# A change to a kernel

A Trainium2 kernel in raw Bass. Each change is traced through the code before it is run; then its result is given, and at the end why.

## The inputs

From the reference program:

~~~python
D_MODEL = 2048
BATCH = 1
SEQ = 256
DEPTH = 1
DEC_BATCH = 1
DEC_SEQ = 64
PAST_LEN = 128
CHUNK = 64
Q_BLOCK = 128
D_FF = 5632
SSM_WIDTH = D_MODEL // 2
SSM_GROUP = 16
SSM_GROUPS = SSM_WIDTH // SSM_GROUP
SSM_STATE = 64
MLA_HEADS = 16
QK_NOPE = 128
QK_ROPE = 64
V_DIM = 128
Q_LORA = 768
KV_LORA = 512
ROPE_THETA = 10000.0
MEM_TOKENS = 256
MEM_HEADS = 4
MEM_HEAD_DIM = 128
MEM_WIDTH = MEM_HEADS * MEM_HEAD_DIM
N_BRANCHES = 3
IN_SPLITS = (SSM_WIDTH,
             SSM_WIDTH + Q_LORA,
             SSM_WIDTH + Q_LORA + KV_LORA,
             SSM_WIDTH + Q_LORA + KV_LORA + QK_ROPE,
             SSM_WIDTH + Q_LORA + KV_LORA + QK_ROPE + MEM_WIDTH)
IN_COLS = IN_SPLITS[-1] + N_BRANCHES * D_MODEL
RMS_EPS = 1e-6
NEG_INF = -1e30
MLA_SCALE = (QK_NOPE + QK_ROPE) ** -0.5
MEM_SCALE = MEM_HEAD_DIM ** -0.5
kernel_name = "chunk_causal_s5_mla_memory_hybrid_step"
~~~

The reference program's inputs, by name, type and shape:

~~~text
x_prompt: float32 [1, 256, 2048]
x_sample: float32 [1, 64, 2048]
cache_kv_latent: float32 [1, 1, 128, 512]
cache_k_rope: float32 [1, 1, 128, 64]
cache_mem_k: float32 [1, 1, 256, 4, 128]
cache_mem_v: float32 [1, 1, 256, 4, 128]
state_ssm_re: float32 [1, 1, 64, 64]
state_ssm_im: float32 [1, 1, 64, 64]
mem_prompt: float32 [1, 256, 2048]
ffn1_norm: float32 [1, 2048]
ffn1_w_gate: float32 [1, 2048, 5632]
ffn1_w_up: float32 [1, 2048, 5632]
ffn1_w_down: float32 [1, 5632, 2048]
mix_norm: float32 [1, 2048]
w_in: float32 [1, 2048, 9024]
q_norm: float32 [1, 768]
w_uq: float32 [1, 768, 3072]
kv_norm: float32 [1, 512]
w_uk: float32 [1, 512, 2048]
w_uv: float32 [1, 512, 2048]
ssm_a_re: float32 [1, 64, 64]
ssm_a_im: float32 [1, 64, 64]
ssm_log_dt: float32 [1, 64]
ssm_b_re: float32 [1, 64, 64, 16]
ssm_b_im: float32 [1, 64, 64, 16]
ssm_c_re: float32 [1, 64, 16, 64]
ssm_c_im: float32 [1, 64, 16, 64]
ssm_d: float32 [1, 64, 16]
ssm_w_glu: float32 [1, 1024, 1024]
ssm_b_glu: float32 [1, 1024]
mem_norm: float32 [1, 2048]
w_mem_k: float32 [1, 2048, 512]
w_mem_v: float32 [1, 2048, 512]
w_br_ssm: float32 [1, 1024, 2048]
w_br_mla: float32 [1, 2048, 2048]
w_br_mem: float32 [1, 512, 2048]
w_out: float32 [1, 2048, 2048]
ffn2_norm: float32 [1, 2048]
ffn2_w_gate: float32 [1, 2048, 5632]
ffn2_w_up: float32 [1, 2048, 5632]
ffn2_w_down: float32 [1, 5632, 2048]
final_norm: float32 [2048]
~~~

## The kernel

This version passes the check below. Parts that the changes do not touch are left out, as marked.

~~~python
from contextlib import ExitStack, contextmanager
import numpy as np
import concourse.bass as bass
from concourse import mybir
F32 = mybir.dt.float32
F32R = mybir.dt.float32r
ACT = mybir.ActivationFunctionType
ALU = mybir.AluOpType
AX_X = mybir.AxisListType.X
P = 128
D = 2048
KD = D // P
N_P, N_S = 256, 64
N = N_P + N_S
PAST = 128
KEYS = N_P + PAST + N_S
D_FF = 5632
WIN = 512
FFN_BLOCKS = D_FF // WIN
SSM_W, Q_LORA, KV_LORA, ROPE, MEM_W = 1024, 768, 512, 64, 512
NOPE, HEADS, MEM_HEADS, HD = 128, 16, 4, 128
# ... lines 22 to 27 left out
MLA_SCALE = (NOPE + ROPE) ** -0.5
MEM_SCALE = HD ** -0.5
S_TILES = 32
S_IT = 4
S_STEPS = S_TILES // S_IT
T_BLK = 4
# ... lines 34 to 36 left out
G_FFN1, G_MIX, G_FFN2, G_FIN, G_MEM, G_Q, G_KV, G_BGLU, G_D = 0, 16, 32, 48, 64, 80, 86, 90, 98
G_COLS = 98 + S_TILES
C_ID, C_PERM, C_COS, C_SIN, C_HALF, C_MASK = 0, 128, 256, 576, 896, 1024
C_COLS = 1280
# ... lines 41 to 46 left out
CH_Z = CH_FFN1 + FFN_CH
CH_MLA = CH_Z + 56
CH_GLU = CH_MLA + 4 * 12
CH_MERGE = CH_GLU + 8
CH_FFN2 = CH_MERGE + 4 * 48
CH_END = CH_FFN2 + FFN_CH
GR_MEM = (0, 0)
# ... lines 54 to 60 stand in the diff
SQ = {"mem": 0, "ffn1": 8, "mix": 16, "q": 24, "kv": 27, "ffn2": 29, "fin": 37}
AP = {"mem": 0, "ffn1": 8, "mix": 16, "q": 24, "kv": 27, "mix2": 29, "ffn2": 37, "fin": 45}
NORM = {"mem": 0, "ffn1": 1, "mix": 2, "q": 3, "kv": 4, "ffn2": 5, "fin": 6}
# ... lines 64 to 75 stand in the diff
    turns=[(0, 0, 128, 2, 0), (1, 0, 128, 2, 128), (0, 128, 128, 2, 256), (1, 128, 128, 2, 384),
# ... lines 77 to 83 stand in the diff
            return ctx.enter_context(nc.psum_tensor(name, shape, F32))
        def sem(name):
            return ctx.enter_context(nc.semaphore(name))
        BASE = 16512
        END = nc.sbuf_usable_end
        class Region:
            def __init__(self, at):
                self.at = at
            def take(self, name, cols, dt=F32):
                shape = [P] + (list(cols) if isinstance(cols, (list, tuple)) else [cols])
                size = 4
                for c in shape[1:]:
                    size *= c
                t = nc.alloc_sbuf_tensor_at(name, shape, dt, offset=self.at)
                self.at += (size + 31) // 32 * 32
                assert self.at <= END, (name, self.at, END)
                return t
        R = Region(BASE)
        const = R.take("const", C_COLS)
# ... lines 103 to 106 left out
        states = R.take("states", [4, S_TILES])
        stats = R.take("stats", [4, 4])
        rstd = R.take("rstd", N)
        rstd_mix = R.take("rstd_mix", N)
        mean = R.take("mean", N)
# ... lines 112 to 115 left out
        n0 = R.at
        sq = R.take("sq", [2, 2, N])
        hf = R.take("hf", [2, 2, N])
# ... lines 119 to 132 left out
        h0 = R.at
        hhi = R.take("hhi", [KD, N], F32R)
        hlo = R.take("hlo", [KD, N], F32R)
        v0 = R.at
        V = Region(v0)
        mkT = V.take("mkT", [MEM_HEADS, 512])
        mv = V.take("mv", [4, MEM_W])
# ... lines 140 to 146 left out
        Z = Region(v16)
# ... lines 148 to 150 left out
        qmT = Z.take("qmT", [MEM_HEADS, N])
        S = Region(Z.at)
        mem_p = [Z.take(f"mem_p{b}", 768) for b in range(2)]
        mem_pT = Z.take("mem_pT", 640)
        ymf = Z.take("ymf", [4, N])
        assert Z.at <= v0 + 61440
        T = Region(v0 + 61440)
        ymhi = T.take("ymhi", [4, N], F32R)
        ymlo = T.take("ymlo", [4, N], F32R)
        T = Region(v0 + 71680)
# ... lines 161 to 166 left out
        pT = S.take("pT", [2, S_IT, P])
# ... lines 168 to 171 left out
        S = Region(v0 + 39680)
# ... lines 173 to 175 left out
        T = Region(v0 + 71680)
        mhi = T.take("mhi", [4, N], F32R)
        mlo = T.take("mlo", [4, N], F32R)
        L = Region(h0)
        cqhi = L.take("cqhi", [6, N], F32R)
        cqlo = L.take("cqlo", [6, N], F32R)
        lathi = L.take("lathi", [4, 512], F32R)
        latlo = L.take("latlo", [4, 512], F32R)
        kr = L.take("kr", [2, KEYS])
# ... lines 185 to 187 left out
        qn = K1.take("qn", [4, N])
        qraw = K1.take("qraw", [2, N])
        qrope = K1.take("qrope", [2, N])
        kn = K1.take("kn", [4, KEYS])
        mla_p0 = K1.take("mla_p0", 576)
        assert K1.at <= v0 + 20480
        ymla = Region(v0 + 20480).take("ymla", [HEADS, N])
        K2 = Region(v0 + 40960)
        vv = K2.take("vv", [4, WIN])
        mla_pT = K2.take("mla_pT", 512)
        mla_p = [mla_p0, K2.take("mla_p1", 576)]
        past = K2.take("past", [4, PAST])
        latf = K2.take("latf", [4, N])
        assert K2.at <= v0 + 61440
# ... lines 202 to 211 stand in the diff
        const_in = sem("const_in")
        x_in = sem("x_in")
# ... lines 214 to 221 left out
        w_used = sem("w_used")
        half_free = [sem("half0_free"), sem("half1_free")]
# ... lines 224 to 229 left out
        hf_hi = sem("hf_hi")
        hf_lo = sem("hf_lo")
# ... lines 232 to 239 left out
        q_turned = sem("q_turned")
        q_rotated = sem("q_rotated")
        scores = sem("scores")
        max_ready = sem("max_ready")
        exp_ready = sem("exp_ready")
        p_ready = sem("p_ready")
        p_turned = sem("p_turned")
        pT_ready = sem("pT_ready")
        pv_done = sem("pv_done")
        pv_out = sem("pv_out")
# ... lines 250 to 264 left out
        s5_x = sem("s5_x")
        s5_y = sem("s5_y")
# ... lines 267 to 273 stand in the diff
        stored = sem("stored")
        def wait(e, s, base, i=None, per=0):
            e.wait_ge(s, base if i is None else i * per + base)
        def rows(w, r0, n, c0, width):
            return w[bass.ds(r0, n * P), bass.ds(c0, width)].rearrange("(t p) c -> p t c", p=P)
        def load(e, c, src, n, width, i=None, per=0):
# ... lines 280 to 282 left out
            e.dma_start(raw[:, slot, 0:n * width].rearrange("p (t c) -> p t c", t=n), src).then_inc(raw_in[slot], 16)
        def round_w(e, c, size, i=None, per=0):
            slot = c % RAW
            wait(e, raw_in[slot], 16 * (c // RAW + 1), i, 16 * per // RAW)
            if c >= SPL:
                wait(e, w_used, c - SPL + 1, i, per)
            e.activation(whi[:, c % SPL, 0:size], raw[:, slot, 0:size], ACT.Copy).then_inc(w_hi, 1)
# ... lines 290 to 297 left out
        def products(e, c, half, n, width, tiles, ahi, alo, k, first, last, cols=N, i=None, per=0):
            wait(e, w_lo, c + 1, i, per)
            s = c % SPL
            wh = whi[:, s, 0:n * width].rearrange("p (t c) -> p t c", t=n)
            wl = wlo[:, s, 0:n * width].rearrange("p (t c) -> p t c", t=n)
            for q in range(n):
                for m in range(tiles):
                    a, b = wh[:, q, m * P:(m + 1) * P], wl[:, q, m * P:(m + 1) * P]
                    ins = three(e, banks[:, 4 * half + m, 0:cols], a, b, ahi[:, k + q, 0:cols], alo[:, k + q, 0:cols],
                                first and q == 0, last and q == n - 1)
            ins.then_inc(w_used, 1)
        def token_products(e, c, half, n, tiles, ahi, alo, k, first, last, i=None, per=0):
            wait(e, w_lo, c + 1, i, per)
            s = c % SPL
            wh = whi[:, s, :].rearrange("p (t c) -> p t c", t=n)
            wl = wlo[:, s, :].rearrange("p (t c) -> p t c", t=n)
            for q in range(n):
                for m in range(tiles):
                    o = banks[:, 4 * half + m, :]
                    sl = slice(m * P, (m + 1) * P)
                    e.matmul(o, ahi[:, k + q, sl], wh[:, q, :], start=first and q == 0, stop=False)
                    e.matmul(o, alo[:, k + q, sl], wh[:, q, :], start=False, stop=False)
                    ins = e.matmul(o, ahi[:, k + q, sl], wl[:, q, :], start=False, stop=last and q == n - 1)
            ins.then_inc(w_used, 1)
# ... lines 322 to 335 left out
        BR = [("ssm", 4, 2, D), ("mla", 8, 2, D + SSM_W), ("mem", 4, 1, D + SSM_W + HEADS * HD)]
# ... lines 337 to 350 left out
        def merge_stream(e, visit, loop=None):
# ... lines 352 to 370 left out
        MLA_ORDER = ([("uq", un, k, n) for un in range(2) for k, n in ((0, 2), (2, 2), (4, 1), (5, 1))]
                     + [("uk", 0, 0, 2), ("uk", 0, 2, 2), ("uv", 0, 0, 2), ("uv", 0, 2, 2)])
        QW = 2 * (NOPE + ROPE)
        def size_of_mla(kind, n):
            return n * (QW if kind == "uq" else WIN)
        with nc.Block() as block:
            @block.sync
            def _(e):
# ... lines 379 to 420 left out
                for c_at, width, half in Z_WIN:
                    for k in range(8):
# ... lines 423 to 425 left out
                        w, at = (t_in["w_kr2"], 0) if width == 128 else (t_in["w_in"], c_at)
                        load(e, c, rows(w, 256 * k, 2, at, width), 2, width)
                        c += 1
                e.wait_ge(pv_out, MEM_HEADS)
                e.dma_start(past[:], t_in["platT"].rearrange("(t p) n -> p t n", p=P)).then_inc(past_in, 16)
                e.dma_start(kr[0:64, 0, N_P:N_P + PAST], t_in["pkrT"]).then_inc(past_in, 16)
                e.dma_start(kr[64:128, 1, N_P:N_P + PAST], t_in["pkrT"]).then_inc(past_in, 16)
                e.wait_ge(hf_ready, AP["kv"] + 2)
                e.dma_start(t_out["latT"].rearrange("(t p) n -> p t n", p=P), latf[:]).then_inc(lat_out, 16)
                e.wait_ge(kr_rotated, 1)
                e.dma_start(t_out["krT"], krot[0:64, :]).then_inc(lat_out, 16)
                with e.Fori(0, 4) as i:
                    for j, (kind, un, k, n) in enumerate(MLA_ORDER):
                        width = QW if kind == "uq" else WIN
                        c_at = e.snap(i * 2 * QW + un * QW) if kind == "uq" else e.snap(i * WIN)
                        load(e, CH_MLA + j, rows(t_in["w_" + kind], k * P, n, c_at, width), n, width, i, 12)
                for w in range(2):
                    for k in range(4):
                        load(e, CH_GLU + 4 * w + k, rows(t_in["ssm_w_glu"], 256 * k, 2, w * WIN, WIN), 2, WIN)
                e.wait_ge(ys_split, 1)
                e.dma_start(t_out["states"], states[:]).then_inc(stored, 16)
                def merge_load(c, item, i, step, g):
                    kind, b, k, half, before = item
                    n = BR[b][2] if kind == "branch" else 2
                    if kind == "out":
                        r_at = (k % 2) * 256 + (i * WIN if step == "body" else 3 * WIN)
                        src = rows(t_in["w_post"], e.snap(r_at) if step == "body" else r_at, 2, (k // 2) * WIN, WIN)
                    elif kind == "gate":
                        c_at = e.snap(i * WIN + (COL_GATE + b * D + WIN)) if step == "body" else COL_GATE + b * D
                        src = rows(t_in["w_in"], 256 * k, 2, c_at, WIN)
                    else:
                        c_at = e.snap(i * WIN + WIN) if step == "body" else 0
                        src = rows(t_in["w_post"], BR[b][3] + n * P * k, n, c_at, WIN)
# ... lines 459 to 462 left out
                for p in range(8):
                    e.wait_ge(hf_ready, AP["fin"] + p + 1)
# ... lines 465 to 467 left out
                e.wait_ge(stored, 48)
                e.wait_ge(lat_out, 32)
            @block.scalar
            def _(e):
                def squares(name, src, pairs, cols=N, groups=None, first_half=0):
                    for p in range(pairs):
# ... lines 474 to 480 left out
                            e.wait_ge(sq_used, SQ[name] + max(p - 3, 0))
                        e.activation(sqs[p % 4][:, :, 0:cols], src[:, 2 * p:2 * p + 2, :], ACT.Square).then_inc(sq_ready, 1)
# ... lines 483 to 492 stand in the diff
                e.activation(s5v[:, V_R], s5v[:, V_AR], ACT.Exp).then_inc(s5_exp, 1)
# ... lines 494 to 504 left out
                e.wait_ge(hf_lo, AP["mem"] + 8)
# ... lines 506 to 607 left out
                def softmax(att, p_sb, h, i=None):
                    wait(e, max_ready, h + 1, i, 4)
                    for t, (q0, nq, k0, nk, bank, col) in enumerate(att["tiles"]):
                        ins = e.activation(p_sb[0:nq, att["pcols"][t]:att["pcols"][t] + nk],
                                           banks[0:nq, bank, col:col + nk], ACT.Exp, scale=att["scale"],
                                           bias=stats[0:nq, 1, t:t + 1], accum_out=stats[0:nq, 2, t:t + 1])
                    ins.then_inc(exp_ready, 1)
# ... lines 615 to 619 left out
                e.wait_ge(w_used, CH_MLA)
                squares("kv", ckvT, 2)
                root("kv", rstd)
                for p in range(2):
                    e.wait_ge(hf_ready, AP["kv"] + p + 1)
                    for q in range(2):
                        ins = e.activation(lathi[:, 2 * p + q, 0:N_P], latf[:, 2 * p + q, 0:N_P], ACT.Copy)
                        ins = e.activation(lathi[:, 2 * p + q, N_P + PAST:KEYS], latf[:, 2 * p + q, N_P:N], ACT.Copy)
# ... lines 628 to 657 stand in the diff
                        ins.then_inc(half_free[0], 1)
# ... lines 659 to 663 left out
            def _(e):
                e.memset(ones[:], 1.0).then_inc(ones_set, 1)
# ... lines 666 to 675 stand in the diff
                split_h("mem", hlo, hhi, 8, 256)
                for c in range(3, 20):
                    split_w(e, CH_MEM + c, 2 * WIN)
                    if c >= 12:
                        split_h("ffn1", hlo, hhi, c - 11, first=c - 12)
# ... lines 681 to 696 left out
                for p in range(2):
                    e.wait_ge(hf_hi, AP["kv"] + p + 1)
# ... lines 699 to 703 left out
                    ins.then_inc(hf_lo, 1)
# ... lines 705 to 707 left out
                e.memset(lathi[:, :, KEYS:512].bitcast(F32), 0.0)
                e.memset(latlo[:, :, KEYS:512].bitcast(F32), 0.0).then_inc(past_lo, 1)
                with e.Fori(0, 4) as i:
                    for j, (kind, un, k, n) in enumerate(MLA_ORDER):
# ... lines 712 to 718 stand in the diff
                    split_w(e, CH_FFN2 + c, 2 * WIN)
                split_h("ffn2", hlo, hhi, 8)
                ffn_splits(CH_FFN2, 3)
            @block.tensor
            def _(e):
# ... lines 724 to 829 left out
                for w, (c_at, width, half) in enumerate(Z_WIN):
                    for k in range(8):
# ... lines 832 to 836 left out
                        if w == 0:
                            e.wait_ge(hf_lo, AP["mix"] + k + 1)
# ... lines 839 to 877 stand in the diff
                e.wait_ge(mean_ready, 2 * NORM["q"] + 1)
                sums("kv", 2)
                e.wait_ge(mean_ready, 2 * NORM["kv"] + 1)
                e.wait_ge(hf_lo, AP["kv"] + 2)
# ... lines 882 to 917 stand in the diff
                    kind, b, k, half, before = item
                    if k == 0 or (kind == "out" and k % 2 == 0):
                        wait(e, half_free[half], g[half] + before, i, 5)
                    if kind == "gate":
                        products(e, c, half, 2, WIN, 4, hhi, hlo, 2 * k, k == 0, k == 7, N, i, 48)
                    elif kind == "branch":
                        name, nch, n, _ = BR[b]
                        if k == 0 and step == "head":
                            e.wait_ge({"ssm": ys_split, "mla": ya_split, "mem": ym_split}[name],
                                      {"ssm": 1, "mla": 2, "mem": 2}[name])
                        products(e, c, half, n, WIN, 4, *acts[name], n * k, k == 0, k == nch - 1, N, i, 48)
                    else:
                        if k == 0:
                            wait(e, m_split, 1 if step == "body" else 4, i, 1)
# ... lines 932 to 937 left out
            def _(e):
                links = [0, None, 0]
                def link(ins):
                    links[0] += 1
                    ins.then_inc(dve_link, 1)
                    wait(e, dve_link, links[0], links[1], links[2])
                @contextmanager
                def loop(trips, links_a_pass):
                    start = links[0]
                    with e.Fori(0, trips) as i:
                        links[1:] = [i, links_a_pass]
                        yield i
                    assert links[0] - start == links_a_pass, (links[0] - start, links_a_pass)
                    links[0] = start + trips * links_a_pass
                    links[1:] = [None, 0]
                def mean_inv(name, pairs, dim, cols=N, bank=0):
                    e.wait_ge(sq_used, SQ[name] + pairs)
                    e.tensor_scalar(mean[:, 0:cols], banks[:, bank, 0:cols], 1.0 / dim, EPS, ALU.mult,
# ... lines 956 to 962 stand in the diff
                        if name == "fin" and p >= 2:
# ... lines 964 to 970 stand in the diff
                def tt(out, a, b, op):
                    link(e.tensor_tensor(out, a, b, op))
                def ts(out, a, s1, op0, s2=None, op1=ALU.bypass):
                    link(e.tensor_scalar(out, a, s1, s2, op0, op1))
# ... lines 975 to 986 left out
                for quarter, out in ((0.0, v[V_PS]), (0.25, v[V_PC])):
# ... lines 988 to 990 left out
                    src = v[V_PH]
# ... lines 992 to 1189 left out
                for w in range(2):
                    e.wait_ge(w_used, CH_Z + 8 * (w + 1))
                    for a in range(S_IT):
                        for j in range(T_BLK):
                            dst = u4[32 * j:32 * j + 32, 16 * w + a:16 * w + a + 13:S_IT, :]
                            src = banks[32 * a:32 * a + 32, 4 * w:4 * w + 4, 0:N].rearrange("p m (c k) -> p m c k", k=T_BLK)
# ... lines 1196 to 1198 left out
                for s in range(S_STEPS):
                    recurrence(s)
                    if s + 1 < S_STEPS:
                        phases(s + 1)
# ... lines 1203 to 1238 stand in the diff
                e.wait_ge(ym_split, 1)
                e.tensor_tensor(ymlo[:], ymf[:], ymhi[:].bitcast(F32), ALU.subtract).then_inc(ym_split, 1)
                cos, sin = const[:, C_COS:C_COS + N], const[:, C_SIN:C_SIN + N]
                tt(krot[:], krraw[:], cos, ALU.mult)
                e.wait_ge(kr_turned, 1)
                tt(mean[:], banks[:, 5, 0:N], sin, ALU.mult)
                e.tensor_tensor(krot[:], krot[:], mean[:], ALU.add).then_inc(kr_rotated, 1)
# ... lines 1246 to 1264 left out
                e.wait_ge(gelu_ready, S_STEPS)
                e.wait_ge(hf_lo, AP["q"] + 3)
                e.wait_ge(sq_used, SQ["kv"] + 2)
                for a in range(S_IT):
                    for j in range(T_BLK):
                        dst = u[32 * a:32 * a + 32].rearrange("p m (c k) -> p m c k", k=T_BLK)
                        src = u4[32 * j:32 * j + 32, a:a + 29:S_IT, :]
# ... lines 1272 to 1305 stand in the diff
                def merge_dve(c, item, i, step, g):
                    kind, b, k, half, before = item
                    if kind == "branch" and k == BR[b][1] - 1:
                        gates = [it[4] for it in merge_order(step) if it[0] == "gate" and it[1] == b][0] + 1
                        wait(e, half_free[0], g[0] + gates, i, 5)
                        wait(e, w_used, c + 1, i, 48)
# ... lines 1312 to 1334 left out
_OUT = {"yT": (D, N), "latT": (KV_LORA, N), "krT": (ROPE, N), "mkT": (MEM_W, 256), "mv": (256, MEM_W),
# ... lines 1336 to 1343 left out
    half = ROPE // 2
# ... lines 1345 to 1352 left out
def kernel(**inp):
# ... lines 1354 to 1356 left out
    col = lambda v: v.reshape(-1, P)
# ... lines 1358 to 1388 left out
    uq = a["w_uq"][0].reshape(Q_LORA, HEADS // 2, 2, NOPE + ROPE)
# ... lines 1390 to 1396 left out
    for name, v in arrays.items():
        feed["i_" + name] = np.ascontiguousarray(v)
        t_in[name] = nc.dram_tensor("i_" + name, v.shape, F32, kind="ExternalInput").ap()
    t_out = {n: nc.dram_tensor("o_" + n, s, F32, kind="ExternalOutput").ap() for n, s in _OUT.items()}
    build(nc, t_in, t_out)
    r = run(nc, [feed], core_ids=[0]).results[0]
    y, lat, kr = (np.asarray(r["o_" + n]).T for n in ("yT", "latT", "krT"))
    st = np.asarray(r["o_states"]).transpose(1, 2, 0).reshape(4, 1, 1, 64, 64)
    cut = lambda v: (v[None, :N_P], v[None, N_P:])
    (y_p, y_s), (l_p, l_s), (k_p, k_s) = cut(y), cut(lat), cut(kr)
    mk = np.asarray(r["o_mkT"]).T.reshape(1, 1, 256, MEM_HEADS, HD)
    mv = np.asarray(r["o_mv"]).reshape(1, 1, 256, MEM_HEADS, HD)
    return tuple(np.ascontiguousarray(v) for v in (
        y_p, y_s, l_p[None], k_p[None], mk, mv, st[0], st[1], l_s[None], k_s[None], st[2], st[3]))
~~~

## The check

Each version is built for the chip and then run in the instruction-level simulator with its race detector on. The run must end, and the outputs must be finite and agree with the reference within bounds. A version can fail by a data race, a semaphore race, a deadlock, NaN or inf, wrong values, a read of memory that it has not written, or a refusal by the build. The simulator fills memory that was never written with NaN and refuses most reads of bytes that still belong to an earlier tile.

## Change 1, to the kernel above

~~~diff
--- before.py
+++ after.py
@@ -54,7 +54,7 @@
 GR_FFN1 = (1, 1)
 GR_Z = (1 + 33, 1 + 33)
 GR_MLA = (GR_Z[0] + 6, GR_Z[1] + 1)
-GR_GLU = (GR_MLA[0] + 8, GR_MLA[1] + 8)
+GR_GLU = (GR_MLA[0] + 16, GR_MLA[1])
 GR_MERGE = (GR_GLU[0] + 1, GR_GLU[1] + 1)
 GR_FFN2 = (GR_MERGE[0] + 20, GR_MERGE[1] + 20)
 GR_END = (GR_FFN2[0] + 33, GR_FFN2[1] + 33)
@@ -64,12 +64,13 @@
 MLA_LINKS, MERGE_LINKS = 12, 3
 AT_MEM, AT_MLA = 0, MEM_HEADS
 MLA_ATT = dict(
-    tiles=[(0, 128, 0, 128, 0, 0), (128, 128, 0, 256, 0, 128), (256, 64, 256, 192, 1, 0)],
+    tiles=[(0, 128, 0, 128, 4, 0), (128, 128, 0, 256, 4, 128), (256, 64, 256, 192, 5, 0)],
     pcols=[0, 128, 384],
-    turns=[(0, 0, 128, 2, 0), (1, 0, 128, 2, 128), (1, 128, 128, 2, 256), (2, 0, 128, 3, 0), (2, 128, 64, 3, 64)],
+    turns=[(0, 0, 128, 6, 0), (1, 0, 128, 6, 128), (1, 128, 128, 6, 256), (2, 0, 128, 6, 384), (2, 128, 64, 6, 448)],
+    copies=[(128, 0, 448, 6, 0), (64, 448, 512, 6, 448)], pv_bank=7,
     pv=[(0, 128, 0, 256, 0, True, False), (1, 128, 256, 128, 128, False, True),
         (2, 128, 384, 64, 256, True, False), (3, 64, 448, 64, 256, False, True)],
-    split=384, total=512, scale=MLA_SCALE, last_rows=64)
+    scale=MLA_SCALE)
 MEM_ATT = dict(
     tiles=[(0, 128, 0, 256, 0, 0), (128, 128, 0, 256, 0, 256), (256, 64, 256, 256, 1, 0)],
     pcols=[0, 256, 512],
@@ -77,7 +78,7 @@
            (2, 0, 128, 3, 0), (2, 128, 128, 3, 64)],
     pv=[(0, 128, 0, 256, 0, True, False), (1, 128, 256, 256, 0, False, True),
         (2, 128, 512, 64, 256, True, False), (3, 128, 576, 64, 256, False, True)],
-    split=512, total=640, scale=MEM_SCALE, last_rows=128)
+    copies=[(128, 0, 512, 2, 0), (128, 512, 640, 3, 0)], pv_bank=4, scale=MEM_SCALE)
 def build(nc, t_in, t_out):
     with ExitStack() as ctx:
         def psum(name, shape):
@@ -202,10 +203,11 @@
         U = Region(v0)
         yshi = U.take("yshi", [8, N], F32R)
         yslo = U.take("yslo", [8, N], F32R)
-        U = Region(h0)
-        gyhi = U.take("gyhi", [8, N], F32R)
-        gylo = U.take("gylo", [8, N], F32R)
-        sgl = Region(v0 + 40960).take("sgl", [4, N])
+        gyhi = Region(v0 + 71680).take("gyhi", [8, N], F32R)
+        gylo = Region(n0).take("gylo", [8, N], F32R)
+        U = Region(v0 + 40960)
+        sgl = U.take("sgl", [8, N])
+        hf2 = U.take("hf2", [2, 2, N])
         yalo = Region(v0 + 20480).take("yalo", [HEADS, N], F32R)
         yahi = Region(v0 + 40960).take("yahi", [HEADS, N], F32R)
         banks = psum("banks", [P, 8, 512])
@@ -267,7 +269,6 @@
         ycur_ready = sem("ycur_ready")
         gelu_ready = sem("gelu_ready")
         gy_split = sem("gy_split")
-        ys_half = sem("ys_half")
         ys_split = sem("ys_split")
         ya_split = sem("ya_split")
         m_split = sem("m_split")
@@ -483,10 +484,10 @@
                 def root(name, out, cols=N):
                     e.wait_ge(mean_ready, 2 * NORM[name] + 2)
                     e.activation(out[:, 0:cols], mean[:, 0:cols], ACT.Sqrt).then_inc(rstd_ready, 1)
-                def round_h(name, out, pairs, cols=N, first=0):
+                def round_h(name, out, pairs, cols=N, first=0, src=hf):
                     for p in range(first, pairs):
                         e.wait_ge(hf_ready, AP[name] + p + 1)
-                        e.activation(out[:, 2 * p:2 * p + 2, 0:cols], hf[:, p % 2, :, 0:cols], ACT.Copy).then_inc(hf_hi, 1)
+                        e.activation(out[:, 2 * p:2 * p + 2, 0:cols], src[:, p % 2, :, 0:cols], ACT.Copy).then_inc(hf_hi, 1)
                 e.wait_ge(s5p_in, 16)
                 e.activation(s5v[:, V_DT], s5p[:, S_LDT], ACT.Exp).then_inc(s5_exp, 1)
                 e.wait_ge(s5_arg, 1)
@@ -628,30 +629,40 @@
                     ins.then_inc(hf_hi, 1)
                 e.wait_ge(past_in, 48)
                 e.activation(lathi[:, :, N_P:N_P + PAST], past[:], ACT.Copy).then_inc(past_hi, 1)
-                with e.Fori(0, 4) as i:
+                for j, (kind, un, k, n) in enumerate(MLA_ORDER):
+                    round_w(e, CH_MLA + j, size_of_mla(kind, n))
+                with e.Fori(0, 3) as i:
                     for j, (kind, un, k, n) in enumerate(MLA_ORDER):
-                        round_w(e, CH_MLA + j, size_of_mla(kind, n), i, 12)
-                    for h in range(4):
-                        softmax(MLA_ATT, mla_p[h % 2], AT_MLA + h, i)
-                for w in range(2):
-                    for k in range(4):
-                        round_w(e, CH_GLU + 4 * w + k, 2 * WIN)
-                for w in range(2):
+                        if j in (3, 5, 8, 10):
+                            h = (3, 5, 8, 10).index(j)
+                            softmax(MLA_ATT, mla_p[h % 2], AT_MLA + h, i)
+                        round_w(e, CH_MLA + 12 + j, size_of_mla(kind, n), i, 12)
+                for c in range(8):
+                    if 3 <= c < 7:
+                        softmax(MLA_ATT, mla_p[(c - 3) % 2], AT_MLA + 12 + c - 3)
+                    round_w(e, CH_GLU + c, 2 * WIN)
+                def glu_gate(w):
                     e.wait_ge(w_used, CH_GLU + 4 * w + 4)
-                    if w == 1:
-                        e.wait_ge(ys_half, 1)
                     for m in range(4):
-                        ins = e.activation(sgl[:, m], banks[:, 4 * w + m, 0:N], ACT.Sigmoid,
+                        ins = e.activation(sgl[:, 4 * w + m], banks[:, 4 * w + m, 0:N], ACT.Sigmoid,
                                            bias=gains[:, G_BGLU + 4 * w + m:G_BGLU + 4 * w + m + 1])
                     ins.then_inc(half_free[w], 1)
-                round_h("mix2", hhi, 8)
+                e.wait_ge(pv_out, AT_MLA + 16)
+                glu_gate(0)
+                round_h("mix2", hhi, 8, src=hf2)
+                for c in range(3):
+                    round_w(e, CH_MERGE + c, 2 * WIN)
+                glu_gate(1)
                 def merge_act(c, item, i, step, g):
                     kind, b, k, half, before = item
                     n = BR[b][2] if kind == "branch" else 2
-                    round_w(e, c, n * WIN, i, 48)
+                    if c >= CH_MERGE + 3:
+                        round_w(e, c, n * WIN, i, 48)
                     first = kind == "out" if b == 0 and step == "body" else kind == "branch"
                     if step != "tail" and first and k == 2:
                         wait(e, w_used, c - 2, i, 48)
+                        if b == 0 and step == "head":
+                            e.wait_ge(ys_split, 1)
                         wait(e, half_free[1], g[1] + (before if b else 0), i, 5)
                         for m in range(4):
                             ins = e.activation(gate[:, m], banks[:, m, 0:N], ACT.Sigmoid)
@@ -666,10 +677,10 @@
                 e.memset(bp[:], 0.0).then_inc(pads_set, 1)
                 e.memset(qp[:], 0.0).then_inc(pads_set, 1)
                 e.memset(tz[:], 0.0).then_inc(pads_set, 1)
-                def split_h(name, out, hi, pairs, cols=N, first=0):
+                def split_h(name, out, hi, pairs, cols=N, first=0, src=hf):
                     for p in range(first, pairs):
                         e.wait_ge(hf_hi, AP[name] + p + 1)
-                        e.tensor_tensor(out[:, 2 * p:2 * p + 2, 0:cols], hf[:, p % 2, :, 0:cols],
+                        e.tensor_tensor(out[:, 2 * p:2 * p + 2, 0:cols], src[:, p % 2, :, 0:cols],
                                         hi[:, 2 * p:2 * p + 2, 0:cols].bitcast(F32), ALU.subtract).then_inc(hf_lo, 1)
                 for c in range(3):
                     split_w(e, CH_MEM + c, 2 * WIN)
@@ -712,7 +723,7 @@
                         split_w(e, CH_MLA + j, size_of_mla(kind, n), i, 12)
                 for c in range(8):
                     split_w(e, CH_GLU + c, 2 * WIN)
-                split_h("mix2", hlo, hhi, 8)
+                split_h("mix2", hlo, hhi, 8, src=hf2)
                 merge_stream(e, lambda c, item, i, step, g: split_w(e, c, (BR[item[1]][2] if item[0] == "branch" else 2) * WIN,
                                                                     i, 48))
                 for c in range(3):
@@ -839,39 +850,43 @@
                         products(e, CH_Z + 8 * w + k, half, 2, width, width // P, hhi, hlo, 2 * k, k == 0, k == 7)
                 for part, s in sorted(s5_at[56], key=lambda a: 5 * a[1] + dict(A=0, B=3, C=6)[a[0]]):
                     s5_pe(part, s)
-                def heads(att, h0_, keys, queries, values, p_sb, pT, extra, i=None):
-                    def score(h):
-                        if h0_ + h >= 1:
-                            wait(e, exp_ready, h0_ + h, i, 4)
-                        for t, (q0, nq, k0, nk, bank, col) in enumerate(att["tiles"]):
-                            ops = [(queries[:, h, q0:q0 + nq], keys[:, h, k0:k0 + nk])] + extra(h, t, q0, nq, k0, nk)
-                            for n_, (a, b) in enumerate(ops):
-                                ins = e.matmul(banks[0:nq, bank, col:col + nk], a, b, start=n_ == 0,
-                                               stop=n_ == len(ops) - 1)
-                        ins.then_inc(scores, 1)
-                    score(0)
-                    for h in range(4):
-                        if h < 3:
-                            score(h + 1)
-                        wait(e, p_ready, h0_ + h + 1, i, 4)
-                        for t, kk, nk, bank, col in att["turns"]:
-                            nq = att["tiles"][t][1]
-                            at = att["pcols"][t] + kk
-                            ins = e.transpose(banks[0:nk, bank, col:col + nq], p_sb[h % 2][0:nq, at:at + nk],
-                                              const[0:nq, C_ID:C_ID + nq])
-                        ins.then_inc(p_turned, 1)
-                        wait(e, pT_ready, h0_ + h + 1, i, 4)
-                        if h0_ + h >= 1:
-                            wait(e, pv_out, h0_ + h, i, 4)
-                        for vt, nr, pc, nq, oc, st, sp_ in att["pv"]:
-                            ins = e.matmul(banks[:, 4, oc:oc + nq], values[0:nr, vt, h * HD:(h + 1) * HD],
-                                           pT[0:nr, pc:pc + nq], start=st, stop=sp_, skip_group_check=True)
-                        ins.then_inc(pv_done, 1)
+                def score(att, h0_, h, keys, queries, extra, i=None):
+                    if h0_ + h >= 1:
+                        wait(e, exp_ready, h0_ + h, i, 4)
+                    for t, (q0, nq, k0, nk, bank, col) in enumerate(att["tiles"]):
+                        ops = [(queries[:, h, q0:q0 + nq], keys[:, h, k0:k0 + nk])] + extra(h, t, q0, nq, k0, nk)
+                        for n_, (a, b) in enumerate(ops):
+                            ins = e.matmul(banks[0:nq, bank, col:col + nk], a, b, start=n_ == 0,
+                                           stop=n_ == len(ops) - 1)
+                    ins.then_inc(scores, 1)
+                def turn(att, h0_, h, p_sb, i=None):
+                    wait(e, p_ready, h0_ + h + 1, i, 4)
+                    if h0_ + h >= 1:
+                        wait(e, pT_ready, h0_ + h, i, 4)
+                    for t, kk, nk, bank, col in att["turns"]:
+                        nq = att["tiles"][t][1]
+                        at = att["pcols"][t] + kk
+                        ins = e.transpose(banks[0:nk, bank, col:col + nq], p_sb[h % 2][0:nq, at:at + nk],
+                                          const[0:nq, C_ID:C_ID + nq])
+                    ins.then_inc(p_turned, 1)
+                def weigh(att, h0_, h, values, pT, i=None):
+                    wait(e, pT_ready, h0_ + h + 1, i, 4)
+                    if h0_ + h >= 1:
+                        wait(e, pv_out, h0_ + h, i, 4)
+                    for vt, nr, pc, nq, oc, st, sp_ in att["pv"]:
+                        ins = e.matmul(banks[:, att["pv_bank"], oc:oc + nq], values[0:nr, vt, h * HD:(h + 1) * HD],
+                                       pT[0:nr, pc:pc + nq], start=st, stop=sp_, skip_group_check=True)
+                    ins.then_inc(pv_done, 1)
                 e.wait_ge(half_free[0], GR_MLA[0])
                 e.wait_ge(half_free[1], GR_MLA[1])
                 e.wait_ge(ycur_ready, S_STEPS)
                 e.wait_ge(memkv_in, 32)
-                heads(MEM_ATT, AT_MEM, mkT, qmT, mv, mem_p, mem_pT, lambda h, t, q0, nq, k0, nk: [])
+                for h in range(MEM_HEADS + 1):
+                    if h < MEM_HEADS:
+                        score(MEM_ATT, AT_MEM, h, mkT, qmT, lambda h, t, q0, nq, k0, nk: [])
+                    if h >= 1:
+                        turn(MEM_ATT, AT_MEM, h - 1, mem_p)
+                        weigh(MEM_ATT, AT_MEM, h - 1, mv, mem_pT)
                 e.wait_ge(pv_out, MEM_HEADS)
                 e.matmul(banks[:, 5, 0:N], const[:, C_PERM:C_PERM + P], krraw[:], start=True, stop=True).then_inc(kr_turned, 1)
                 sums("q", 3)
@@ -882,36 +897,56 @@
                 e.wait_ge(past_lo, 2)
                 e.wait_ge(kr_rotated, 2)
                 e.wait_ge(past_in, 48)
-                with e.Fori(0, 4) as i:
+                def extra(h, t, q0, nq, k0, nk):
+                    ops = [(qrope[:, h // 2, q0:q0 + nq], kr[:, h % 2, k0:k0 + nk])]
+                    if t < 2:
+                        m0 = C_MASK + (128 if t == 0 else 0)
+                        ops.append((const[0:1, C_HALF:C_HALF + nq], const[0:1, m0:m0 + nk]))
+                    return ops
+                def attend(part, h, base, i=None):
+                    if part == "S":
+                        if h == 0:
+                            wait(e, half_free[0], GR_MLA[0] + base - AT_MLA + 4, i, 4)
+                            wait(e, q_rotated, (base - AT_MLA) // 2 + 2, i, 2)
+                        score(MLA_ATT, base, h, kn, qn, extra, i)
+                    elif part == "T":
+                        turn(MLA_ATT, base, h, mla_p, i)
+                    else:
+                        weigh(MLA_ATT, base, h, vv, mla_pT, i)
+                def mla_pass(first, i=None):
+                    beside = {} if first else {0: ["S0"], 2: ["S1", "T0"], 3: ["V0"], 5: ["S2", "T1"], 6: ["V1"],
+                                               7: ["S3", "T2"], 8: ["V2"], 9: ["T3"], 10: ["V3"]}
+                    n_pass = 0 if first else 1
                     for j, (kind, un, k, n) in enumerate(MLA_ORDER):
-                        half = un if kind == "uq" else 0 if kind == "uk" else 1
-                        prior = {"uq": 0, "uk": 1, "uv": 1}[kind]
+                        c = CH_MLA + 12 * n_pass + j
+                        for part in beside.get(j, []):
+                            attend(part[0], int(part[1]), AT_MLA, i)
+                        if j == 10:
+                            if not first:
+                                wait(e, exp_ready, AT_MLA + 4, i, 4)
+                            for r in range(2):
+                                e.matmul(banks[:, 5 - r, 0:N], const[:, C_PERM:C_PERM + P], qraw[:, r], start=True,
+                                         stop=True).then_inc(q_turned, 1)
                         if k == 0:
-                            wait(e, half_free[half], GR_MLA[half] + prior, i, 2)
+                            group = un if kind == "uq" else 2 if kind == "uk" else 3
+                            wait(e, half_free[0], GR_MLA[0] + 4 * n_pass + group, i, 4)
                         if kind == "uq":
-                            products(e, CH_MLA + j, half, n, QW, 3, cqhi, cqlo, k, k == 0, k == 5, N, i, 12)
+                            products(e, c, 0, n, QW, 3, cqhi, cqlo, k, k == 0, k == 5, N, i, 12)
                         elif kind == "uk":
-                            products(e, CH_MLA + j, half, n, WIN, 4, lathi, latlo, k, k == 0, k == 2, KEYS, i, 12)
+                            products(e, c, 0, n, WIN, 4, lathi, latlo, k, k == 0, k == 2, KEYS, i, 12)
                         else:
-                            token_products(e, CH_MLA + j, half, n, 4, lathi, latlo, k, k == 0, k == 2, i, 12)
-                    wait(e, half_free[0], GR_MLA[0] + 2, i, 2)
-                    wait(e, half_free[1], GR_MLA[1] + 2, i, 2)
-                    for un in range(2):
-                        e.matmul(banks[:, 5 + un, 0:N], const[:, C_PERM:C_PERM + P], qraw[:, un], start=True,
-                                 stop=True).then_inc(q_turned, 1)
-                    wait(e, q_rotated, 2, i, 2)
-                    def extra(h, t, q0, nq, k0, nk):
-                        ops = [(qrope[:, h // 2, q0:q0 + nq], kr[:, h % 2, k0:k0 + nk])]
-                        if t < 2:
-                            m0 = C_MASK + (128 if t == 0 else 0)
-                            ops.append((const[0:1, C_HALF:C_HALF + nq], const[0:1, m0:m0 + nk]))
-                        return ops
-                    heads(MLA_ATT, AT_MLA, kn, qn, vv, mla_p, mla_pT, extra, i)
-                    wait(e, pv_out, AT_MLA + 4, i, 4)
+                            token_products(e, c, 0, n, 4, lathi, latlo, k, k == 0, k == 2, i, 12)
+                mla_pass(True)
+                with e.Fori(0, 3) as i:
+                    mla_pass(False, i)
                 e.wait_ge(gy_split, 2)
-                for w in range(2):
-                    for k in range(4):
-                        products(e, CH_GLU + 4 * w + k, w, 2, WIN, 4, gyhi, gylo, 2 * k, k == 0, k == 3)
+                beside = [["S0"], ["S1", "T0"], ["V0", "S2", "T1"], ["V1", "S3", "T2"], ["V2", "T3", "V3"]]
+                for c in range(8):
+                    for part in beside[c] if c < 5 else []:
+                        attend(part[0], int(part[1]), AT_MLA + 12)
+                    if c == 4:
+                        e.wait_ge(pv_out, AT_MLA + 16)
+                    products(e, CH_GLU + c, c // 4, 2, WIN, 4, gyhi, gylo, 2 * (c % 4), c % 4 == 0, c % 4 == 3)
                 e.wait_ge(hf_lo, AP["mix2"] + 8)
                 acts = {"ssm": (yshi, yslo), "mla": (yahi, yalo), "mem": (ymhi, ymlo)}
                 def merge_pe(c, item, i, step, g):
@@ -956,7 +991,7 @@
                                     ALU.add).then_inc(mean_ready, 1)
                     e.wait_ge(mean_ready, 2 * NORM[name] + 1)
                     e.reciprocal(mean[:, 0:cols], mean[:, 0:cols]).then_inc(mean_ready, 1)
-                def apply(name, src, rs, g, pairs, cols=N):
+                def apply(name, src, rs, g, pairs, cols=N, out=hf):
                     for p in range(pairs):
                         if AP[name] + p >= 2:
                             e.wait_ge(hf_lo, AP[name] + p - 1 if name != "fin" else AP[name])
@@ -964,7 +999,7 @@
                             e.wait_ge(y_out[p % 2], 16 * (p // 2))
                         for q in range(2):
                             t = 2 * p + q
-                            ins = e.scalar_tensor_tensor(out=hf[:, p % 2, q, 0:cols], in0=src[:, t, 0:cols],
+                            ins = e.scalar_tensor_tensor(out=out[:, p % 2, q, 0:cols], in0=src[:, t, 0:cols],
                                                          scalar=gains[:, g + t:g + t + 1], in1=rs[:, 0:cols],
                                                          op0=ALU.mult, op1=ALU.mult)
                         ins.then_inc(hf_ready, 1)
@@ -1203,36 +1238,39 @@
                     if s + 2 < S_STEPS:
                         powers(s + 2)
                     outputs(s)
-                def heads(att, h0_, p_sb, pT, out, i=None):
-                    nt = 3
-                    def biggest(h):
-                        wait(e, scores, h0_ + h + 1, i, 4)
-                        for t, (q0, nq, k0, nk, bank, col) in enumerate(att["tiles"]):
-                            ins = e.reduce_max(stats[0:nq, 0, t:t + 1], banks[0:nq, bank, col:col + nk], AX_X)
-                        link(ins)
-                        e.tensor_scalar(stats[:, 1, 0:nt], stats[:, 0, 0:nt], -att["scale"], None,
-                                        ALU.mult).then_inc(max_ready, 1)
-                    biggest(0)
+                def biggest(att, h0_, h, i=None):
+                    wait(e, scores, h0_ + h + 1, i, 4)
+                    for t, (q0, nq, k0, nk, bank, col) in enumerate(att["tiles"]):
+                        ins = e.reduce_max(stats[0:nq, 0, t:t + 1], banks[0:nq, bank, col:col + nk], AX_X)
+                    link(ins)
+                    e.tensor_scalar(stats[:, 1, 0:3], stats[:, 0, 0:3], -att["scale"], None,
+                                    ALU.mult).then_inc(max_ready, 1)
+                def normalise(att, h0_, h, p_sb, i=None):
+                    wait(e, exp_ready, h0_ + h + 1, i, 4)
+                    link(e.reciprocal(stats[:, 3, 0:3], stats[:, 2, 0:3]))
+                    for t, (q0, nq, k0, nk, bank, col) in enumerate(att["tiles"]):
+                        a = p_sb[h % 2][0:nq, att["pcols"][t]:att["pcols"][t] + nk]
+                        ins = e.tensor_scalar(a, a, stats[0:nq, 3, t:t + 1], None, ALU.mult)
+                    ins.then_inc(p_ready, 1)
+                def take_turned(att, h0_, h, pT, i=None):
+                    wait(e, p_turned, h0_ + h + 1, i, 4)
+                    for nr, a, b, bank, col in att["copies"]:
+                        ins = e.tensor_copy(pT[0:nr, a:b], banks[0:nr, bank, col:col + b - a])
+                    ins.then_inc(pT_ready, 1)
+                def take_out(att, h0_, h, o, i=None):
+                    wait(e, pv_done, h0_ + h + 1, i, 4)
+                    src = banks[:, att["pv_bank"], 0:N]
+                    if len(o.shape) == 3:
+                        src = src.rearrange("p (o n) -> p o n", o=1)
+                    e.tensor_copy(o, src).then_inc(pv_out, 1)
+                def heads(att, h0_, p_sb, pT, out):
+                    biggest(att, h0_, 0)
                     for h in range(4):
-                        wait(e, exp_ready, h0_ + h + 1, i, 4)
-                        link(e.reciprocal(stats[:, 3, 0:nt], stats[:, 2, 0:nt]))
-                        for t, (q0, nq, k0, nk, bank, col) in enumerate(att["tiles"]):
-                            a = p_sb[h % 2][0:nq, att["pcols"][t]:att["pcols"][t] + nk]
-                            ins = e.tensor_scalar(a, a, stats[0:nq, 3, t:t + 1], None, ALU.mult)
-                        ins.then_inc(p_ready, 1)
+                        normalise(att, h0_, h, p_sb)
                         if h < 3:
-                            biggest(h + 1)
-                        wait(e, p_turned, h0_ + h + 1, i, 4)
-                        sp_, last = att["split"], att["last_rows"]
-                        e.tensor_copy(pT[:, 0:sp_], banks[:, 2, 0:sp_])
-                        e.tensor_copy(pT[:, sp_:sp_ + 64], banks[:, 3, 0:64])
-                        e.tensor_copy(pT[0:last, sp_ + 64:sp_ + 128], banks[0:last, 3, 64:128]).then_inc(pT_ready, 1)
-                        wait(e, pv_done, h0_ + h + 1, i, 4)
-                        o = out(h)
-                        src = banks[:, 4, 0:N]
-                        if len(o.shape) == 3:
-                            src = src.rearrange("p (o n) -> p o n", o=1)
-                        e.tensor_copy(o, src).then_inc(pv_out, 1)
+                            biggest(att, h0_, h + 1)
+                        take_turned(att, h0_, h, pT)
+                        take_out(att, h0_, h, out(h))
                 heads(MEM_ATT, AT_MEM, mem_p, mem_pT, lambda h: ymf[:, h, :])
                 e.wait_ge(pv_out, MEM_HEADS)
                 e.tensor_copy(ymhi[:], ymf[:]).then_inc(ym_split, 1)
@@ -1272,34 +1310,69 @@
                         e.tensor_copy(dst[:, :, 0:B_P, j], src[:, :, 0:B_P])
                         ins = e.tensor_copy(dst[:, :, B_P:B_P + B_S, j], src[:, :, B_P + 1:BLKS])
                 link(ins)
-                with loop(4, MLA_LINKS) as i:
-                    for un in range(2):
-                        wait(e, w_used, CH_MLA + 4 * un + 4, i, 12)
-                        e.tensor_copy(qn[:, 2 * un:2 * un + 2, :], banks[:, 4 * un:4 * un + 2, 0:N])
-                        e.tensor_copy(qraw[:, un], banks[:, 4 * un + 2, 0:N]).then_inc(half_free[un], 1)
-                    wait(e, w_used, CH_MLA + 10, i, 12)
-                    e.tensor_copy(kn[:], banks[:, 0:4, 0:KEYS]).then_inc(half_free[0], 1)
-                    wait(e, w_used, CH_MLA + 12, i, 12)
-                    e.tensor_copy(vv[:], banks[:, 4:8, :]).then_inc(half_free[1], 1)
-                    for un in range(2):
-                        tt(qrope[:, un], qraw[:, un], cos, ALU.mult)
-                        wait(e, q_turned, un + 1, i, 2)
-                        tt(mean[:], banks[:, 5 + un, 0:N], sin, ALU.mult)
-                        e.tensor_tensor(qrope[:, un], qrope[:, un], mean[:], ALU.add).then_inc(q_rotated, 1)
-                    at = e.snap(i * 4)
-                    heads(MLA_ATT, AT_MLA, mla_p, mla_pT, lambda h: ymla[:, bass.ds(at + h, 1), :], i)
-                e.wait_ge(pv_out, AT_MLA + 16)
                 e.tensor_copy(gyhi[:], u[:]).then_inc(gy_split, 1)
                 e.wait_ge(gy_split, 1)
                 e.tensor_tensor(gylo[:], u[:], gyhi[:].bitcast(F32), ALU.subtract).then_inc(gy_split, 1)
-                for w in range(2):
-                    e.wait_ge(half_free[w], GR_GLU[w] + 1)
-                    e.tensor_tensor(u[:, 4 * w:4 * w + 4], u[:, 4 * w:4 * w + 4], sgl[:], ALU.mult).then_inc(ys_half, 1)
-                e.wait_ge(ys_half, 2)
+                def take_window(group, base, i=None):
+                    wait(e, w_used, CH_MLA + 12 * base + (4, 8, 10, 12)[group], i, 12)
+                    if group < 2:
+                        e.tensor_copy(qn[:, 2 * group:2 * group + 2, :], banks[:, 0:2, 0:N])
+                        ins = e.tensor_copy(qraw[:, group], banks[:, 2, 0:N])
+                    elif group == 2:
+                        ins = e.tensor_copy(kn[:], banks[:, 0:4, 0:KEYS])
+                    else:
+                        ins = e.tensor_copy(vv[:], banks[:, 0:4, :])
+                    ins.then_inc(half_free[0], 1)
+                def rotate(un, base, i=None):
+                    tt(qrope[:, un], qraw[:, un], cos, ALU.mult)
+                    wait(e, q_turned, 2 * base + un + 1, i, 2)
+                    tt(mean[:], banks[:, 5 - un, 0:N], sin, ALU.mult)
+                    e.tensor_tensor(qrope[:, un], qrope[:, un], mean[:], ALU.add).then_inc(q_rotated, 1)
+                    if un == 0:
+                        wait(e, q_rotated, 2 * base + 1, i, 2)
+                for group in range(3):
+                    take_window(group, 0)
+                rotate(0, 0)
+                rotate(1, 0)
+                take_window(3, 0)
+                with loop(3, MLA_LINKS) as i:
+                    at = e.snap(i * 4)
+                    A = AT_MLA
+                    out = lambda h: ymla[:, bass.ds(at + h, 1), :]
+                    biggest(MLA_ATT, A, 0, i)
+                    normalise(MLA_ATT, A, 0, mla_p, i)
+                    biggest(MLA_ATT, A, 1, i)
+                    take_turned(MLA_ATT, A, 0, mla_pT, i)
+                    take_out(MLA_ATT, A, 0, out(0), i)
+                    take_window(0, 1, i)
+                    normalise(MLA_ATT, A, 1, mla_p, i)
+                    biggest(MLA_ATT, A, 2, i)
+                    take_turned(MLA_ATT, A, 1, mla_pT, i)
+                    take_out(MLA_ATT, A, 1, out(1), i)
+                    normalise(MLA_ATT, A, 2, mla_p, i)
+                    biggest(MLA_ATT, A, 3, i)
+                    take_turned(MLA_ATT, A, 2, mla_pT, i)
+                    take_window(1, 1, i)
+                    take_out(MLA_ATT, A, 2, out(2), i)
+                    normalise(MLA_ATT, A, 3, mla_p, i)
+                    take_turned(MLA_ATT, A, 3, mla_pT, i)
+                    take_window(2, 1, i)
+                    take_out(MLA_ATT, A, 3, out(3), i)
+                    rotate(0, 1, i)
+                    rotate(1, 1, i)
+                    take_window(3, 1, i)
+                heads(MLA_ATT, AT_MLA + 12, mla_p, mla_pT, lambda h: ymla[:, 12 + h, :])
+                e.wait_ge(pv_out, AT_MLA + 16)
+                apply("mix2", x, rstd_mix, G_MIX, 8, out=hf2)
+                e.wait_ge(w_used, CH_GLU + 8)
+                tt(u[:], gyhi[:].bitcast(F32), gylo[:].bitcast(F32), ALU.add)
+                e.wait_ge(half_free[0], GR_GLU[0] + 1)
+                e.wait_ge(half_free[1], GR_GLU[1] + 1)
+                tt(u[:], u[:], sgl[:], ALU.mult)
                 link(e.tensor_copy(yshi[:], u[:]))
                 e.tensor_tensor(yslo[:], u[:], yshi[:].bitcast(F32), ALU.subtract).then_inc(ys_split, 1)
                 e.wait_ge(ys_split, 1)
-                apply("mix2", x, rstd_mix, G_MIX, 8)
+                e.wait_ge(hf_lo, AP["mix2"] + 8)
                 e.tensor_copy(yahi[:], ymla[:]).then_inc(ya_split, 1)
                 e.wait_ge(ya_split, 1)
                 e.tensor_tensor(yalo[:], ymla[:], yahi[:].bitcast(F32), ALU.subtract).then_inc(ya_split, 1)
~~~

### Trace

1. The hunks in order.
- GR_GLU: half 0 gains 16 grants over MLA, half 1 none.
- MLA_ATT: scores in banks 4 and 5, turns in bank 6, weighted sum in bank 7. Both dicts gain `copies` and `pv_bank`.
- Regions: gyhi at v0+71680, gylo at n0, sgl widened to 8, new hf2 behind it.
- `ys_half` removed.
- `round_h` gets a `src`.
- ACT: softmax is interleaved with weight rounding, `glu_gate` is added, mix2 reads hf2, three merge chunks are rounded before `glu_gate(1)`, and `merge_act` skips those three.
- Pool: split of mix2 from hf2.
- PE: `heads` is split into score, turn and weigh; MLA becomes one first pass, three loop passes, and the last heads beside GLU.
- DVE: the same parts, reordered; u is rebuilt from gyhi and gylo.

2. Grants of half 0. Each pass does four `take_window`, each with `half_free[0]` +1, so four passes give 16, matching GR_GLU. PE waits GR_MLA[0] + 4·n_pass + group. In loop trip 0 group 1 needs +5, which DVE's `take_window(0, 1)` gives after `w_used` reaches CH_MLA+16. The last score waits +12+4 = 16 and `q_rotated` 12//2+2 = 8; four passes of two rotations give 8. The counts agree.

3. MLA_LINKS is 12. A DVE loop pass has four `biggest` (one link each), four `normalise` (one each) and two `rotate` (two `tt` each): 4+4+4 = 12. The assertion holds.

4. Does a window overwrite an operand that a score still needs? Window 0 replaces qn[0:2] after j=3's product; S0 and S1 were issued at j=0 and j=2, ahead of it, and the Trainium skill's TensorE page says matmuls start and complete in program order. Window 1 waits for j=7, after S2 and S3. kn is replaced after j=9, and vv after j=11, with V3 issued at j=10. qrope is rewritten only after `take_window(2, 1, i)`. All are covered.

5. PSUM banks. Windows use 0–3. S writes 4 and 5 after `exp_ready`; T writes 6 after the previous `pT_ready`; V writes 7 after `pv_out`. In the loop passes the rotation matmuls into 5 and 4 wait `exp_ready, AT_MLA + 4`, and DVE reads `banks[:, 5 - un, 0:N]` accordingly. The turn columns end at 512: 384+64, then 448+64. GLU half 1 waits `pv_out, AT_MLA + 16` at c == 4. No two engines are left together in a bank.

6. Can the interleaved softmax jam the pipeline inside MLA? S1 at j=2 needs softmax 0, which ACT runs after rounding j=0..2. Even with a split ring of only two, chunk 2 needs j=0's product alone, and that precedes S1. T3 at j=9 needs softmax 3, after rounding j=9, which needs at most j=7's product. In GLU, T3 at c=4 needs softmax 3 after rounding c=5, which needs at most c=3's product. These cycles do not close.

7. Buffers. sgl (10240 bytes) lies over vv and mla_pT, and hf2 (v0+51200 to 56320) lies over mla_p1, past and 768 bytes of latf. ACT writes sgl only after `e.wait_ge(pv_out, AT_MLA + 16)`, and DVE writes hf2 after the same count. The order against the DMA out of latf is left open here; yahi already covers those bytes in the passing code, and the DVE lines rewritten here hold no `lat_out` wait. gylo exactly covers sq and hf (5120+5120). u's address is left out. `tt(u[:], gyhi…, gylo…)` waits `w_used, CH_GLU + 8`, so PE is done with both.

8. mix2 moves ahead of ys_split. DVE's `apply` needs Pool's `hf_lo`; Pool needs ACT's `hf_hi`; ACT reaches `round_h("mix2", …)` after `glu_gate(0)`, which needs `w_used` CH_GLU+4. PE gets there once heads 12–15 have progressed. So mix2 runs through, and DVE next waits for CH_GLU+8, then for `half_free[0]` and `half_free[1]`, each GR_GLU + 1.

9. Who gives the `half_free[1]` increment? Only `glu_gate(1)`. On ACT it stands behind
`for c in range(3): round_w(e, CH_MERGE + c, 2 * WIN)`.
Can those three roundings finish first? `round_w` begins with `wait(e, raw_in[slot], 16 * (c // RAW + 1), …)`, so merge chunks 0–2 must have been loaded.

10. Where are they loaded? On the sync queue, in printed and unchanged order: eight GLU loads, then `e.wait_ge(ys_split, 1)`, then the DMA of `states`, and only then `def merge_load(…)`, which can be called only after its definition. The calling lines are left out but must follow. The earlier printed loads end with CH_GLU + 7, and `raw_in` for a slot counts that slot's chunks, so no earlier load meets the wait.

11. Does anything raise `ys_split` earlier? The one printed increment is on DVE's yslo subtraction, after `tt(u[:], u[:], sgl[:], ALU.mult)`, hence after `e.wait_ge(half_free[1], GR_GLU[1] + 1)`. With GR_GLU[1] = GR_MLA[1] and no half 1 grants during MLA, that count needs `glu_gate(1)` itself.

12. The cycle, then:
- ACT at `round_w(CH_MERGE + 0)` waits for `raw_in`.
- SP cannot issue that load before `ys_split` is 1.
- DVE cannot raise `ys_split` before `half_free[1]` reaches GR_GLU[1]+1.
- ACT raises that only in `glu_gate(1)`, after the waiting `round_w`.

Before the change, ACT finished both gates before mix2 and touched no merge chunk until after it, and mix2 followed `ys_split`, so the sync wait was harmless. PE and Pool stall too, since merge chunk 0 is never split.

13. The new `ys_split` wait in `merge_act` is never reached. The merge's later use of mhi over gyhi comes after DVE's rebuild of u and does not matter here.

14. Weighing: the MLA interleave, its counts, banks and buffers hold on the printed lines. The early rounding of three merge chunks closes a four-step cycle across ACT, SP and DVE. It does not depend on timing, and no earlier fault was found. The forecast is a deadlock late in the GLU stage.

Verdict before the run: it deadlocks (chance of passing: 4 in 100).

### Result

The version deadlocked.

~~~text
DeadlockException: Deadlock detected!
simulate(): machine quiescent with 55 timeline(s) still parked — deadlock:
  core 0 I-13702: parked on SemWait { wait: SyncWait { sync_type: semaphore, id: 118, ant_name: Some("half1_free"), wait_mode: sem_ge_imm, wait_value: Some(36), wait_reg: None }, receive_overhead_ns: 7 }
  core 0 I-2483: parked on SemWait { wait: SyncWait { sync_type: semaphore, id: 113, ant_name: Some("raw_in2"), wait_mode: sem_ge_imm, wait_value: Some(2096), wait_reg: None }, receive_overhead_ns: 4 }
  core 0 I-3714: parked on SemWait { wait: SyncWait { sync_type: semaphore, id: 114, ant_name: Some("w_hi"), wait_mode: sem_ge_imm, wait_value: Some(393), wait_reg: None }, receive_overhead_ns: 35 }
[cut]
~~~

## Trying a fix

Steps 9 to 12 found it. `half1_free` parked at 36 is GR_GLU[1] + 1; `raw_in2` at 2096 is the 131st load of its slot, likely merge chunk 0, and `w_hi` at 393 its split. The repair can free the merge loads from `ys_split`; moving the `states` store keeps the early rounding.

~~~diff
--- before.py
+++ after.py
@@ -444,6 +444,4 @@
                     for k in range(4):
                         load(e, CH_GLU + 4 * w + k, rows(t_in["ssm_w_glu"], 256 * k, 2, w * WIN, WIN), 2, WIN)
-                e.wait_ge(ys_split, 1)
-                e.dma_start(t_out["states"], states[:]).then_inc(stored, 16)
                 def merge_load(c, item, i, step, g):
                     kind, b, k, half, before = item
@@ -467,4 +465,6 @@
                 e.wait_ge(y_out[0], 64)
                 e.wait_ge(y_out[1], 64)
+                e.wait_ge(ys_split, 1)
+                e.dma_start(t_out["states"], states[:]).then_inc(stored, 16)
                 e.wait_ge(stored, 48)
                 e.wait_ge(lat_out, 32)
~~~

SP can now load merge chunks 0 to 2 as their slots come free, so ACT reaches `glu_gate(1)` and DVE raises `ys_split`. The `states` store keeps its own wait and still precedes the wait for `stored` at 48, so the count is unchanged. The risk is a later write to `states` in a left-out line, which is unlikely, or a second fault in the merge, such as an overlap of `gate` or `mhi`, that the deadlock hid. Chance of passing: 85 in 100.

The patched version passed the check.

The pass confirms that the circle is open and that `stored` still reaches 48; the patched version was not run on a chip. The patch cures the fault. It gives up the chance for the `states` store to overlap the merge and second FFN, and keeps the early rounding. Moving `glu_gate(1)` ahead of the three roundings would also open the circle, but take back that part. That no left-out line rewrites `states` later was a guess, and the pass fits it.

## Why change 1 failed

A queue passes its waits in order, so a load inherits every wait that stands ahead of it, even one meant for an unrelated store. Before the change, ACT finished both gates before any merge rounding, so the sync wait was harmless. A chip would hang too (not run); the Trainium skill's page on hangs names unsatisfiable semaphore waits as a cause.

The trace in hindsight. The forecast was right. Steps 9 to 12 decided it. Step 10 inferred the place of the merge loads from `def merge_load(…)`, since the calling lines are left out; the pass after the wait was moved supports it. Step 7 left the `lat_out` order and u's address open. The patched version changes neither, and its pass covers both in the simulator only.

To carry over. When an engine's work for a later stage is moved ahead of an increment, follow that work's inputs back through the load queue: an unrelated store's wait standing before those loads may need the very increment that was pushed behind.
